# A change to a kernel

A Trainium2 kernel in raw Bass. Each change is traced through the code before it is run; then its result is given, and at the end why.

## The inputs

From the reference program:

~~~python
D_MODEL = 1024
BATCH = 1
SEQ = 1024
DEPTH = 2
N_EVEN = (DEPTH + 1) // 2
N_ODD = DEPTH // 2
DN_ALPHA = (2.0 * DEPTH) ** 0.25
DN_BETA = (8.0 * DEPTH) ** -0.25
RNN_WIDTH = D_MODEL // 2
RNN_HEADS = 8
RNN_HEAD_DIM = RNN_WIDTH // RNN_HEADS
CONV_WIDTH = 4
RG_C = 8.0
MLA_HEADS = 8
MLA_NOPE = 64
MLA_ROPE = 32
MLA_V = 64
MLA_Q_RANK = D_MODEL // 4
MLA_KV_RANK = D_MODEL // 8
MLA_WIDTH = MLA_HEADS * MLA_V
ROPE_THETA = 10000.0
Q_BLOCK = 128
AB_WIDTH = RNN_WIDTH + MLA_WIDTH
AB_IN = RNN_WIDTH + AB_WIDTH + MLA_Q_RANK + MLA_KV_RANK + MLA_ROPE
SSD_INNER = 2 * D_MODEL
SSD_HEAD_DIM = 64
SSD_HEADS = SSD_INNER // SSD_HEAD_DIM
SSD_GROUPS = 4
SSD_STATE = 128
SSD_CHUNK = 128
SSD_CONV_DIM = SSD_INNER + 2 * SSD_GROUPS * SSD_STATE
SSD_IN = SSD_INNER + SSD_CONV_DIM + SSD_HEADS
DEPTH_2 = 1
HEAD_DIM = 64
W_CONV = D_MODEL // 2
W_ATTN = D_MODEL - W_CONV
N_CONV_GROUPS = W_CONV // HEAD_DIM
N_ATTN_HEADS = W_ATTN // HEAD_DIM
CONV_K = 3
D_FF = 4 * D_MODEL
def setup_inputs(seed=0):
    out = dict(first_inputs(seed))
    for name, value in second_inputs(seed + 1).items():
        if name != "x":
            out[name + "_2"] = value
    return out
def setup_inputs(seed=0):
    import zlib
    import numpy as np
    out = dict(_drawn_inputs(seed))
    spreads = {}
    factors = {'ab_gate_a_b': 8.0,
     'ab_gate_x_b': 8.0,
     'mla_q_norm': 8.0,
     'mla_kv_norm': 8.0,
     'ssd_conv_b': 3.063,
     'g_ple_2': 39.678,
     'ab_conv_b': 2.729}
    for name, (base, spread) in spreads.items():
        noise = np.random.default_rng([zlib.crc32(name.encode()), seed]).standard_normal(out[name].shape)
        drawn = base * np.exp(spread * noise) if base else spread * noise
        out[name] = __import__('jax').numpy.asarray(drawn.astype(out[name].dtype))
    for name, factor in factors.items():
        out[name] = (out[name] * factor).astype(out[name].dtype)
    return out
~~~

## The kernel

This version passes the check below. Parts that the changes do not touch are left out, as marked.

~~~python
import concourse.bass as bass
from concourse import mybir
from contextlib import ExitStack
import numpy as np
F32 = mybir.dt.float32
F32R = mybir.dt.float32r
BF16 = mybir.dt.bfloat16
I32 = mybir.dt.int32
ALU = mybir.AluOpType
ACT = mybir.ActivationFunctionType
AX = mybir.AxisListType
P = 128
# ... lines 13 to 19 left out
MLA_H = 8
# ... lines 21 to 57 left out
HEAD_TURNS = [4, 0, 5, 1, 6, 2, 3, 7]
HEAD_ORDER = [0, 1, 2, 4, 5, 6, 3, 7]
HEAD_AFTER = {("cb", 0): 4, ("cc", 1): 0, ("cb", 1): 5, ("cc", 2): 1, ("cb", 2): 6, ("cc", 3): 2, ("cb", 3): 3}
SB_BANK_USE = [use for key in SB_ORDER if key[0] != "k" for use in (key, ("head", HEAD_AFTER.get(key))) if use[1] is not None] + [("head", 7)]
SB_FILL = [
    [(2, 1), (2, 0), (3, 0), (2, 0), (2, 0), (2, 0), (2, 1), (2, 1), (2, 1), (1, 2), (2, 1), (3, 0), (2, 2), (2, 2)],
    [(2, 1), (2, 1), (2, 0), (3, 1), (2, 1), (1, 0), (3, 1), (4, 0), (3, 1), (4, 0), (3, 1), (4, 0), (2, 2), (2, 2)],
    [(2, 1), (2, 1), (2, 0), (3, 1), (2, 1), (1, 0), (3, 1), (4, 0), (3, 1), (4, 0), (3, 1), (4, 0), (2, 2), (2, 2)],
    [(2, 1), (2, 1), (2, 0), (2, 1), (2, 0), (3, 0), (2, 1), (2, 1), (2, 0), (2, 1), (2, 0), (1, 0), (2, 0), (0, 0)]]
SB_STEPS = NU + 2
SB_WIDE = [max(0, j * P - hf * HB) for hf, j in SB_UNITS]
def sb_finished(m, step, place):
    done = 24 + sum(a + b for mm in range(m) for a, b in SB_FILL[mm]) + sum(a + b for a, b in SB_FILL[m][:step])
    done += SB_FILL[m][step][0] if place else 0
    return [SB_ORDER[n] for n in range(done // 8, (done + SB_FILL[m][step][place]) // 8)]
def sb_bank_turn(key):
    return SB_BANK_USE.index(key)
CC_STEPS = []
for _m in range(4):
    for _step in range(SB_STEPS):
        _cbs = [("cb", k[1], None) for k in sb_finished(_m, _step, 0) if k[0] == "cb"]
        _taps = [("tap", _m, d) for d in range(3) if _step > d and ("cu", _m) in sb_finished(_m, _step - d - 1, 0)]
        CC_STEPS += _cbs + _taps if (_m, _step) in HEAD_STEPS else _taps + _cbs
        CC_STEPS += [("cb", k[1], None) for k in sb_finished(_m, _step, 1) if k[0] == "cb"]
def cc_step(kind, m, d=None):
    return CC_STEPS.index((kind, m, d)) + 1
ROOT_PRODUCTS = 5
MIX_PIECES = [0, 0, 1, 0, 1, 0, 1, 0, 0, 1, 0, 0, 1, 1, 1, 1]
DT_STEPS = 23
TWO_PI_PARTS = (6.28125, 0.0019350051879882812, 3.019916050561733e-07)
OUT_UNITS = [(0, None), (1, None)] + [(k, half) for half in range(2) for k in range(2, 8)]
LN1_STEPS = ([("add", None, 1)] + [("add", 0, k) for k in range(2, 8)] + [("mean", 0, None)]
             + [("sub", 0, k) for k in range(4)] + [("add", 1, 2)] + [("sub", 0, k) for k in range(4, 8)]
             + [("add", 1, k) for k in range(3, 8)] + [("mean", 1, None)] + [("sub", 1, k) for k in range(8)])
LAST_SPLITS = [(0, 0), (1, 0), (2, 0), (0, 1), (1, 1), (2, 1), (3, 0), (3, 1)]
LAST_SQUARES = [(0, 0), (1, 0), (0, 1), (1, 1), (2, None), (3, None)]
def last_split(m, half):
    return 4 * (GROUPS - 1) + LAST_SPLITS.index((m, half)) + 1
def last_square(m, half):
    return 4 * (GROUPS - 1) + LAST_SQUARES.index((m, half)) + 1
LAST_GATES = [(6, 0), (7, 0), (6, 1), (7, 1)]
def gate_turn(k, half):
    return 2 * k + half if k < 6 else 12 + LAST_GATES.index((k, half))
def square_turn(k, half):
    return gate_turn(k, half)
def ln1_step(*key):
    return LN1_STEPS.index(key) + 1
def half_cols(half):
    return slice(0, TOK) if half is None else slice(half * HB, (half + 1) * HB)
CONV_PAIR = [0, 1, 2, 0]
MLA_ROWS = [6, 7, 4, 5, 2, 3, 0, 1]
# ... lines 109 to 119 stand in the diff
for _u in range(MLA_H):
    for _i in range(8):
        MLA_RING.append((_i, _u))
        if _u + 1 == MLA_H:
            continue
        if _i == 1:
            MLA_RING.append(("q", _u + 1))
        if _i == 3:
            MLA_RING.append(("k", _u + 1))
            MLA_PARTS.append(("k", _u + 1))
        if _i == 5 and (_u + 1) % VALUE_HEADS == 0:
            MLA_RING += [("v", _u + 1, 0), ("v", _u + 1, 1)]
            MLA_PARTS += [("v", _u + 1, 0), ("v", _u + 1, 1)]
HEAD_PRODUCTS = [_k for _u in range(MLA_H) for _k in [("q", _u)] + [("k", _u), ("v", _u, 0)] * (_u % VALUE_HEADS == 0)]
MLA_TURN = {_key: _n for _n, _key in enumerate(MLA_RING)}
def mla_high(*key):
    return MLA_HIGHS.index(key) + 1
def high_part(*key):
    return 2 + MLA_PARTS.index(key) + 1
def low_done(*key):
    return (1 if key[1] == 0 else 2) + MLA_PARTS.index(key) + 1
def mla_pair(key):
    return (MLA_TURN[key] + 1) % 2
def gate_slab(t):
    return N_GATE + t if t < 6 else N_LAT + 4 + t - 6
def chunk_width(c):
    i, p = MLA_CHUNKS[c]
    return 2 * P * 2 - (P if p == i else 0)
FFN_ORDER = [("up", 0, 0), ("up", 0, 2), ("up", 0, 1), ("up", 0, 3)]
for _b in range(1, FFN_BLOCKS):
    FFN_ORDER += ([("up", _b, 0), ("up", _b, 2)] + [("down", _b - 1, _s) for _s in range(4)]
                  + [("up", _b, 1), ("up", _b, 3)])
FFN_ORDER += [("last", FFN_BLOCKS - 1, _s) for _s in range(4)]
FFN_AT = {_key: N_FFN + _n for _n, _key in enumerate(FFN_ORDER)}
RING = 8
ENTRY, ENTRY_OWNER, FREED = {}, [], {}
_freed = 0
for _key in FFN_ORDER:
    if _key[0] == "last":
        break
    _n, _size = FFN_AT[_key], 4 if _key[0] == "up" else 7
    ENTRY[_n], FREED[_n] = len(ENTRY_OWNER), _freed
    ENTRY_OWNER += [(_n, _i if _i < _size - 1 else None) for _i in range(_size)]
    _freed += _size - 1
for _n in range(N_PLE - 4, NSLAB):
    ENTRY[_n] = len(ENTRY_OWNER)
    ENTRY_OWNER += [(_n, None)] * 4
assert all(ENTRY[_n] % 4 == 0 for _n in range(N_PLE - 4, NSLAB))
DOWN_ADDS = 28 * (FFN_BLOCKS - 1)
LAST_FREED = _freed
BANK = {1: 4, 2: 4, 6: 5, 5: 6, 3: 6, 7: 7, 4: 7}
# ... lines 171 to 194 left out
def program(nc, x_t, pos, w, vec, rows, consts, p_t, out):
    ctx = ExitStack()
    with ctx:
# ... lines 198 to 207 left out
        def region(specs):
            at, got = base[0], []
            for name, shape, dt in specs:
                t, at = place(at, name, shape, dt)
                got.append(t)
# ... lines 213 to 354 left out
        s_slab = sem("slab_done")
        s_evac = [sem("evac_even"), sem("evac_odd")]
# ... lines 357 to 391 left out
        s_tp = sem("mla_chunk_turned")
        s_thi = sem("mla_chunk_hi_made")
# ... lines 394 to 396 left out
        s_add = sem("mla_parts_added")
# ... lines 398 to 532 left out
        def _(pool):
# ... lines 534 to 569 left out
            for u in range(MLA_H):
                if u + 1 < MLA_H:
# ... lines 572 to 576 left out
                if u == MLA_H - 1:
                    pool.wait_ge(s_slab, N_OUT_A)
                    n = N_HEADS + MLA_H - 3
# ... lines 580 to 584 left out
                if u + 3 < MLA_H:
                    head_slab(u + 3)
                elif u + 1 < MLA_H:
                    next_slab(N_HEADS + u + 3)
            for n in range(N_HEADS + MLA_H + 2, N_OUT2 + 2):
# ... lines 590 to 677 left out
        def _(pe):
# ... lines 679 to 761 left out
            def ring_freed(key):
# ... lines 763 to 770 left out
                elif kind == "k":
                    pe.wait_ge(s_kvl, low_done("k", u))
                elif kind == "v":
# ... lines 774 to 810 left out
            def score_rows(u, i):
                j, b = MLA_ROWS[i], 2 * mla_pair((i, u))
                if i == 0:
                    pe.wait_ge(s_mql, u + 1)
                    pe.wait_ge(s_kvl, low_done("k", u))
                ring_freed((i, u))
                for qq, kk in ((QH, KH), (QL, KH), (QH, KL)):
                    for lo in range(0, (j + 1) * P, HB):
                        hi = min(lo + HB, (j + 1) * P)
                        nc.tensor.matmul(PS[:, b + lo // HB, 0:hi - lo], qq[:, u % 2, j * P:(j + 1) * P], kk[:, u % 2, lo:hi],
                                         start=(qq is QH and kk is KH), stop=True, skip_group_check=True)
                nc.tensor.matmul(PS[:, b + j // 4, (j % 4) * P:(j % 4 + 1) * P], ident_b[:, :], negq_b[:, :],
                                 start=False, stop=True, skip_group_check=True).then_inc(s_s, 1)
            def turn_chunk(u, c):
                (i, p), n = MLA_CHUNKS[c], NCH * u + c
                pe.wait_ge(s_sc, 8 * u + 2 * (4 - i))
                if n >= 2:
                    pe.wait_ge(s_tlo, n - 1)
                else:
                    pe.wait_ge(s_kvl, low_done("v", 0, 0))
                at_ = 0
                for kt in (2 * p, 2 * p + 1):
                    for j in (2 * i, 2 * i + 1):
                        if kt <= j:
                            mm = nc.tensor.transpose(PS[:, 4 + n % 2, at_:at_ + P], PB[:, MLA_ROWS.index(j) % 4, kt * P:(kt + 1) * P], CN[:, C_ID, :])
                            at_ += P
                mm.then_inc(s_tp, 1)
            def chunk_values(u, c):
                (i, p), n = MLA_CHUNKS[c], NCH * u + c
                if c == 0:
                    pe.wait_ge(s_kvl, low_done("v", u - u % VALUE_HEADS, 1))
                if c in (0, 7) and u:
                    pe.wait_ge(s_add, 2 * u - (c == 0))
                pe.wait_ge(s_tlo, n + 1)
                b, q0 = 6 + i // 2, i % 2 * 2 * P
                for src in (PTH, PTL):
                    for e in range(2):
                        late = P if e and p == i else 0
                        mm = nc.tensor.matmul(PS[:, b, q0 + late:q0 + 2 * P], value_weights(u, 2 * p + e),
                                              src[:, n % 4, 2 * P * e:2 * P * (e + 1) - late],
                                              start=(c in (0, 7) and e == 0 and src is PTH), stop=True, skip_group_check=True)
                mm.then_inc(s_pv, 1)
            def first_out(tiles):
                for k in tiles:
                    pe.wait_ge(s_ylo, k + 1)
                    mm = product(pair(N_OUT_A % 2), N_OUT_A, XH, XL, [k], 0, range(8))
                return mm
            head_queries(0)
            head_keys(0)
            head_values(0)
            for u in range(MLA_H):
# ... lines 862 to 912 stand in the diff
                for k in tiles:
                    for wt, acts in ((w_hi, (XH, XL)), (w_lo, (XH,))):
                        for a in acts:
                            mm = nc.tensor.matmul(PS[:, 2 * (n % 2) + half, :], wt[:, n % 2, k, :], a[:, k, half_cols(half)],
                                                  start=(k == 0 and wt is w_hi and a is XH), stop=(k == KT - 1 and wt is w_lo))
                return mm
            def half_mean(half):
                ln1["c"].wait(pe, ln1_step("add", half, 7))
                nc.tensor.matmul(PS[:, 4 + half, :], CN[:, C_ONES, :], MU[:, half_cols(half)], start=True, stop=True).then_inc(ln1["cs"].sem, 1)
            def half_sum(half, k):
                ln1["sq"].wait(pe, 8 * half + k + 1)
                nc.tensor.matmul(PS[:, 6 + half, :], CN[:, C_ONES, :], half_place(half, k),
                                 start=(k == 0), stop=(k == KT - 1)).then_inc(ln1["ss"].sem, 1)
            for u in range(2, len(OUT_UNITS)):
                n, half = N_OUT_A + u, OUT_UNITS[u][1]
                take(n)
                if u == 8:
                    half_tiles(n, half, range(4))
                    half_mean(0)
                    half_tiles(n, half, range(4, 8)).then_inc(s_slab, 1)
                elif u == 9:
                    for k in range(KT):
                        mm = half_tiles(n, half, [k])
                        if k == KT - 1:
                            mm.then_inc(s_slab, 1)
                        half_sum(0, k)
                else:
                    half_tiles(n, half, range(8)).then_inc(s_slab, 1)
            def norm_mean(s, total):
                s["c"].wait(pe, 7)
                for half in range(2):
                    mm = nc.tensor.matmul(PS[:, 4 + half, :], CN[:, C_ONES, :], total[:, half * HB:(half + 1) * HB],
                                          start=True, stop=True)
                mm.then_inc(s["cs"].sem, 1)
            def norm_sums(s):
                for k in range(KT):
                    s["sq"].wait(pe, k + 1)
                    for half in range(2):
                        mm = nc.tensor.matmul(PS[:, 6 + half, :], CN[:, C_ONES, :], SQN[:, k % 2, half * HB:(half + 1) * HB],
                                              start=(k == 0), stop=(k == KT - 1))
                    mm.then_inc(s["ss"].sem, 1)
            def square_total(s):
                s["ss"].wait(pe, KT - 1)
                for half in range(2):
                    mm = nc.tensor.matmul(PS[:, 6 + half, :], CN[:, C_ONES, :], ACC[:, half * HB:(half + 1) * HB], start=True, stop=True)
                mm.then_inc(s["cs"].sem, 1)
            pe.wait_ge(s_w_ready, 4 * (N_DT + 1))
            for k in range(KT):
                ln1["lo"].wait(pe, k + 1)
                half_tiles(N_DT, 0, [k])
            half_mean(1)
# ... lines 964 to 1116 left out
            def proj_piece(g):
# ... lines 1118 to 1126 left out
                elif g == 0:
# ... lines 1128 to 1159 left out
            def sb_piece(i, k):
# ... lines 1161 to 1163 left out
                if k == 0:
# ... lines 1165 to 1173 left out
                    elif i > 1:
# ... lines 1175 to 1202 left out
            def sb_suffix(m, t):
# ... lines 1204 to 1208 left out
                elif first:
# ... lines 1210 to 1300 left out
            def up(b, q):
# ... lines 1302 to 1307 left out
                for k in range(KT):
# ... lines 1309 to 1320 left out
                    elif k % 2:
# ... lines 1322 to 1324 left out
            def down(b, s):
                n = FFN_AT["down", b, s]
                e, d = ENTRY[n], 4 * b + s
                for i, j in enumerate(SEVEN):
# ... lines 1329 to 1336 left out
                    elif d:
# ... lines 1338 to 1365 left out
            for kind, b, q in FFN_ORDER:
                if kind == "up":
                    up(b, q)
                elif kind == "down":
# ... lines 1370 to 1406 left out
        def _(act):
# ... lines 1408 to 1417 left out
            for k in range(8):
                if k == 0:
                    act.wait_ge(s_pos, 16)
                elif k == 1 or k % 2 == 0:
# ... lines 1422 to 1427 left out
                elif k == 3:
                    act.dma_start(CN[:, :, :], consts).then_inc(s_const, 16)
                elif k == 4:
# ... lines 1431 to 1467 left out
                n = gate_slab(4 + t)
                act.wait_ge(s_slab, n + 1)
                act.wait_ge(s_yr, t + 1)
                nc.scalar.activation(H[:, 4 + t, :], flat(n % 2), ACT.Silu).then_inc(s_evac[n % 2], 1)
            silu_gate(0)
            silu_gate(1)
            act.wait_ge(s_yr, 4)
            act.dma_start(LR[64:128, 0, :].bitcast(I32), pos.partition_broadcast(64)).then_inc(s_pos, 16)
            for j in range(3):
                n = N_LAT + j
                if j == 0:
                    act.wait_ge(s_tr, 11)
                    nc.scalar.activation(TRIG[64:128, :], AN[64:128, 0, :], ACT.Sin).then_inc(s_sin, 1)
                    act.wait_ge(s_sin, 1)
                act.wait_ge(s_slab, n + 1)
                nc.scalar.activation(CQ[:, j, :], flat(n % 2), ACT.Copy).then_inc(s_evac[n % 2], 1)
                act.wait_ge(s_evac[n % 2], n // 2 + 1)
                if j:
                    act.wait_ge(s_ss, j)
                nc.scalar.activation(SQ[:, 0, :], CQ[:, j, :], ACT.Square).then_inc(s_sq, 1)
            for r in range(2):
                if r == 0:
                    nc.scalar.preload_act_table_set("natural_log_exp_and_others")
                act.wait_ge(s_ss, r + 2)
                inverse_root(LR[:, r, :], flat(2 + r), 256 >> r, EPS6, s_rs, 2 * r, s_rs)
            act.wait_ge(s_kr, 3)
            for b in range(2):
                nc.scalar.activation(KH[64:128, b, :], KF[64:128, :], ACT.Copy).then_inc(s_kvh, 1)
            silu_gate(2)
            act.wait_ge(s_gmm, 8)
            for j in range(3):
                act.wait_ge(s_lat, j + 1)
                nc.scalar.activation(CQH[:, j, :] if j < 2 else CKH[:, :], CQ[:, j, :], ACT.Copy).then_inc(s_lhi, 1)
            silu_gate(3)
            def q_hi(u):
                act.wait_ge(s_qf, u + 1)
                nc.scalar.activation(QH[:, u % 2, :], QL_f[:, u % 2, :], ACT.Copy).then_inc(s_mqh, 1)
            def k_hi(u):
                head_product(act, "k", u)
                nc.scalar.activation(KH[0:64, u % 2, :], flat(mla_pair(("k", u)))[0:64, :], ACT.Copy).then_inc(s_kvh, 1)
            def v_hi(u):
                if u % VALUE_HEADS:
                    return
                for j in range(2):
                    if j == 0:
                        head_product(act, "v", u, 0)
                    else:
                        act.wait_ge(s_slab, N_HEADS + u + 1)
                    for t, at_, h0, h1 in value_places(u):
                        done = nc.scalar.activation(value_part(t, at_, h1 - h0, j, 0), value_bank(u, j, h0, h1), ACT.Copy)
                    done.then_inc(s_kvh, 1)
# ... lines 1519 to 1524 stand in the diff
                row = PB[:, i % 4, 0:(MLA_ROWS[i] + 1) * P]
                act.wait_ge(s_ri, 8 * u + i + 1)
                nc.scalar.activation(row, row, ACT.Copy, scale=SUMS[:, u % 2, i:i + 1]).then_inc(s_sc, 1)
            def chunk_hi(u, c):
                n, wide = NCH * u + c, chunk_width(c)
                act.wait_ge(s_tp, n + 1)
                if n >= 4:
                    act.wait_ge(s_pv, n - 3)
                nc.scalar.activation(PTH[:, n % 4, 0:wide], PS[:, 4 + n % 2, 0:wide], ACT.Copy).then_inc(s_thi, 1)
            def low_part(u, b):
                o = slice(64 * (u % 2), 64 * (u % 2) + 64)
                act.wait_ge(s_pv, NCH * u + (7 if b else NCH))
                if u >= 2:
                    act.wait_ge(s_evac[0], (N_HEADS + 1) // 2 + u // 2)
                nc.scalar.activation(LOW[o, half_cols(b)], PS[64:128, 6 + b, :], ACT.Copy).then_inc(s_thi, 1)
            def gated_hi(k):
                nc.scalar.activation(XH[:, k, :], H[:, k, :], ACT.Copy).then_inc(s_yhi, 1)
            q_hi(0)
            k_hi(0)
            v_hi(0)
            nc.scalar.preload_act_table_set("natural_log_exp_and_others")
            for u in range(MLA_H):
                more = u + 1 < MLA_H
# ... lines 1548 to 1593 stand in the diff
                    n = N_OUT_A + u - 2
                    act.wait_ge(s_evac[n % 2], n // 2 + 1)
# ... lines 1596 to 1602 stand in the diff
            gated_hi(KT - 1)
            for u in range(2, 10):
                x_again(u)
            def norm_squares(s, k):
                if k >= 2:
                    s["ss"].wait(act, k - 1)
                nc.scalar.activation(SQN[:, k % 2, :], H[:, k, :], ACT.Square).then_inc(s["sq"].sem, 1)
            def norm_root(s, eps):
                nc.scalar.preload_act_table_set("natural_log_exp_and_others")
                s["ss"].wait(act, KT)
                inverse_root(RS[:, :], flat(3), D, eps, s["v"].sem, s["v"].base, s["rs"].sem)
            def norm_hi(s, k):
                s["t"].wait(act, k + 1)
                nc.scalar.activation(XH[:, k, :], TN[:, k % 2, :], ACT.Copy).then_inc(s["hi"].sem, 1)
            def norm_act(s, bias=None, split=True, ready=None, keep=False):
                for k in range(KT):
                    if bias:
                        s["c"].wait(act, k + 9)
                    else:
                        ready.wait(act, k + 1)
                    norm_squares(s, k)
                norm_root(s, EPS5 if bias else EPS6)
                for k in range(KT):
                    if not bias:
                        norm_hi(s, k)
                        continue
                    s["t"].wait(act, k + 1)
                    nc.scalar.activation(H[:, k, :], TN[:, k % 2, :], ACT.Identity, bias=col(bias, k)).then_inc(s["h"].sem, 1)
                    if keep:
                        for k_ in (k - 1, k)[k == 0:1 + (k == KT - 1)]:
                            if k_ >= 0:
                                s["h"].wait(act, k_ + 1)
                                act.dma_start(h_kept[k_, :, :], H[:, k_, :]).then_inc(s_hk, 16)
                    if split:
                        s["h"].wait(act, k + 1)
                        nc.scalar.activation(XH[:, k, :], H[:, k, :], ACT.Copy).then_inc(s["hi"].sem, 1)
            def half_square(half, k):
                ln1["c"].wait(act, ln1_step("sub", half, k))
                if k >= 2 + 2 * half:
                    ln1["ss"].wait(act, 8 * half + k - 1 - 2 * half)
                nc.scalar.activation(half_place(half, k), H[:, k, half_cols(half)], ACT.Square).then_inc(ln1["sq"].sem, 1)
            def half_root(half):
                r = RS[:, half_cols(half)]
                ln1["ss"].wait(act, 8 * half + 8)
                nc.scalar.activation(r, PS[:, 6 + half, :], ACT.Ln, scale=1.0 / D, bias=EPS5).then_inc(ln1["v"].sem, 1)
                ln1["v"].wait(act, half + 1)
                nc.scalar.activation(r, r, ACT.Exp, scale=-0.5).then_inc(ln1["rs"].sem, 1)
            def half_out(half, k):
                c = 8 * half + k
                h = H[:, k, half_cols(half)]
                ln1["t"].wait(act, c + 1)
                nc.scalar.activation(h, TN[:, k % 2, half_cols(half)], ACT.Identity, bias=col("ln1_b", k)).then_inc(ln1["h"].sem, 1)
# ... lines 1655 to 1695 left out
            def decays(g, c):
# ... lines 1697 to 1703 left out
                elif c == 2:
                    act.wait_ge(s_cs, 6 * g + 6)
                elif g:
# ... lines 1707 to 1738 left out
            def last_gated():
# ... lines 1740 to 1746 left out
                def squared(m, half=None):
# ... lines 1748 to 1750 left out
                    elif m == 1:
# ... lines 1752 to 1854 left out
            def sb_copies(key):
# ... lines 1856 to 1861 left out
                elif kind == "q":
                    nc.scalar.activation(QHI[:, :], flat(3 if m else 2), ACT.Copy, scale=SB_SCALE).then_inc(s_qh, 1)
                elif kind == "k":
# ... lines 1865 to 2050 left out
        def _(dve):
# ... lines 2052 to 2141 left out
                dve.wait_ge(s_rs, 2 + 2 * (j // 2))
                lat(v.scalar_tensor_tensor(out=CQ[:, j, :], in0=CQ[:, j, :], scalar=col("qn", j) if j < 2 else col("kvn"),
                                           in1=LR[:, j // 2, :], op0=ALU.mult, op1=ALU.mult))
            lat.wait()
            for j in range(3):
                dve.wait_ge(s_lhi, j + 1)
                hi, lo = (CQH[:, j, :], CQL[:, j, :]) if j < 2 else (CKH[:, :], CKL[:, :])
                v.tensor_tensor(lo, CQ[:, j, :], hi.bitcast(F32), ALU.subtract).then_inc(s_llo, 1)
            def key_rope_lo(b):
                dve.wait_ge(s_kvh, b + 1)
                v.tensor_tensor(KL[64:128, b, :], KF[64:128, :], KH_f[64:128, b, :], ALU.subtract).then_inc(s_kvl, 1)
            def q_turned(u):
                head_product(dve, "q", u)
                v.scalar_tensor_tensor(out=QL_f[:, u % 2, :], in0=flat(mla_pair(("q", u))), scalar=MLA_SCALE, in1=TRIG[:, :],
                                       op0=ALU.mult, op1=ALU.mult).then_inc(s_qf, 1)
            def k_lo(u):
                dve.wait_ge(s_kvh, high_part("k", u))
                v.tensor_tensor(KL[0:64, u % 2, :], flat(mla_pair(("k", u)))[0:64, :], KH_f[0:64, u % 2, :], ALU.subtract).then_inc(s_kvl, 1)
            def v_lo(u, halves=range(2)):
                if u % VALUE_HEADS:
                    return
                for j in halves:
                    dve.wait_ge(s_kvh, high_part("v", u, j))
                    for t, at_, h0, h1 in value_places(u):
                        done = v.tensor_tensor(value_part(t, at_, h1 - h0, j, 64), value_bank(u, j, h0, h1),
                                               value_part(t, at_, h1 - h0, j, 0).bitcast(F32), ALU.subtract)
                    done.then_inc(s_kvl, 1)
            def neg_max(u, i):
                dve.wait_ge(s_s, 8 * u + i + 1)
                v.tensor_reduce(NMX[:, u % 2, i:i + 1], flat(mla_pair((i, u)))[:, 0:(MLA_ROWS[i] + 1) * P], AX.X, ALU.max,
                                negate=True).then_inc(s_mx, 1)
            def invert(u, i):
                r = SUMS[:, u % 2, i:i + 1]
                dve.wait_ge(s_e, 8 * u + i + 1)
                v.reciprocal(r, r).then_inc(s_ri, 1)
            def chunk_lo(u, c):
                n, wide = NCH * u + c, chunk_width(c)
                dve.wait_ge(s_thi, mla_high("chunk", u, c))
                v.tensor_tensor(PTL[:, n % 4, 0:wide], PS[:, 4 + n % 2, 0:wide], PTH_f[:, n % 4, 0:wide], ALU.subtract).then_inc(s_tlo, 1)
            def add_low(u, b):
                o, cols_ = slice(64 * (u % 2), 64 * (u % 2) + 64), half_cols(b)
                dve.wait_ge(s_thi, mla_high("low", u, b))
                v.tensor_tensor(LOW[o, cols_], PS[0:64, 6 + b, :], LOW[o, cols_], ALU.add).then_inc(s_add, 1)
            key_rope_lo(0)
            q_turned(0)
            dve.wait_ge(s_mqh, 1)
            v.tensor_tensor(QL[:, 0, :], QL_f[:, 0, :], QH_f[:, 0, :], ALU.subtract).then_inc(s_mql, 1)
            k_lo(0)
            v_lo(0, [0])
            v.memset(SM[:, 5, 0:1], 0.0).then_inc(s_evac[1], MLA_H // 2)
            for u in range(MLA_H):
# ... lines 2193 to 2240 stand in the diff
            v.tensor_tensor(H[:, KT - 1, :], H[:, KT - 1, :], LOW[:, :], ALU.mult).then_inc(s_evac[0], 1)
            dve.wait_ge(s_yhi, KT)
            dve.wait_ge(s_ylo, KT - 1)
            v.tensor_tensor(XL[:, KT - 1, :], H[:, KT - 1, :], XH_f[:, KT - 1, :], ALU.subtract).then_inc(s_ylo, 1)
            def total_up(c, total, k, n):
                if k:
                    dve.wait_ge(s_evac[n % 2], n // 2 + 1)
                    if k > 1:
                        c.wait()
                    c(v.tensor_tensor(total, H[:, 0, :] if k == 1 else total, H[:, k, :], ALU.add))
            centre1 = Tally(dve, ln1["c"].sem)
            def out_unit(u):
                k, half = OUT_UNITS[u]
                n, cols_ = N_OUT_A + u, half_cols(half)
                dve.wait_ge(s_slab, n + 1)
                dve.wait_ge(s_xr[u % 2], 16 * (u // 2 + 1))
                src = flat(n % 2) if half is None else PS[:, 2 * (n % 2) + half, :]
                v.scalar_tensor_tensor(out=H[:, k, cols_], in0=XR[:, u % 2, cols_], scalar=ALPHA, in1=src,
                                       op0=ALU.mult, op1=ALU.add).then_inc(s_evac[n % 2], 1)
                if u:
                    dve.wait_ge(s_evac[n % 2], n // 2 + 1)
                    if u > 1:
                        centre1.wait()
                    centre1(v.tensor_tensor(MU[:, cols_], H[:, 0, :] if u == 1 else MU[:, cols_], H[:, k, cols_], ALU.add))
            def half_centre(half):
                ln1["cs"].wait(dve, half + 1)
                centre1.wait()
                centre1(v.tensor_scalar(MU[:, half_cols(half)], PS[:, 4 + half, :], 1.0 / D, None, ALU.mult)); centre1.wait()
            def half_sub(half, k):
                centre1(v.tensor_tensor(H[:, k, half_cols(half)], H[:, k, half_cols(half)], MU[:, half_cols(half)], ALU.subtract))
            def half_scaled(half, k):
                c, cols_ = 8 * half + k, half_cols(half)
                if k == 0:
                    ln1["rs"].wait(dve, half + 1)
                if k >= 2:
                    ln1["lo"].wait(dve, c - 1)
                v.scalar_tensor_tensor(out=TN[:, k % 2, cols_], in0=H[:, k, cols_], scalar=col("ln1_g", k), in1=RS[:, cols_],
                                       op0=ALU.mult, op1=ALU.mult).then_inc(ln1["t"].sem, 1)
                if k:
                    half_low(half, k - 1)
            def half_low(half, k):
                ln1["hi"].wait(dve, 8 * half + k + 1)
                v.tensor_tensor(XL[:, k, half_cols(half)], H[:, k, half_cols(half)], XH_f[:, k, half_cols(half)],
                                ALU.subtract).then_inc(ln1["lo"].sem, 1)
            for u in range(8):
                out_unit(u)
            half_centre(0)
            for k in range(4):
                half_sub(0, k)
            out_unit(8)
            for k in range(4, 8):
# ... lines 2292 to 2310 left out
            def norm_two(c):
# ... lines 2312 to 2316 left out
                def low(k):
# ... lines 2318 to 2320 left out
                for k in range(KT):
# ... lines 2322 to 2325 left out
                    if k > 1:
                        low(k - 2)
                low(KT - 2)
                low(KT - 1)
# ... lines 2330 to 2552 left out
            def sb_lows(key):
# ... lines 2554 to 2558 left out
                elif kind == "k":
                    dve.wait_ge(s_kh, m + 1)
                    v.tensor_tensor(KLO[:, :], flat(0), KHI[:, :].bitcast(F32), ALU.subtract).then_inc(s_kl, 1)
                elif kind == "cc":
# ... lines 2563 to 2568 left out
                elif kind == "cu":
# ... lines 2570 to 2572 left out
                elif kind == "cb":
# ... lines 2574 to 2883 left out
def _layout(inputs):
# ... lines 2885 to 2896 left out
    out.append(slabs(wa[:, 0:512], 8))
# ... lines 2898 to 2902 left out
    out.append(bd.reshape(1, P, 1024))
    gates = slabs(wa[:, 512:1536], 8)
    out.append(gates[:6])
    out.append(slabs(wa[:, 1536:1792], 8))
    out.append(slabs(wa[:, 1792:1920], 8))
    kr = wa[:, 1920:1952]
    krs = np.concatenate([np.zeros((D, 64), np.float32), kr, kr[:, 16:], kr[:, :16]], 1)
    out.append(slabs(krs, 8))
    out.append(gates[6:])
    uq = f["mla_w_uq"][0].reshape(2, P, MLA_H, 96)
    ukv = f["mla_w_ukv"][0].reshape(P, MLA_H, 128)
    for h in range(MLA_H):
# ... lines 2915 to 2922 left out
        out.append(s.reshape(1, P, 1024))
# ... lines 2924 to 2926 left out
    out.append(slabs(pad(ws[:, 5120:5152], 128), 8))
# ... lines 2928 to 2936 left out
    for g in range(GROUPS):
        out.append(part["z", g])
        if g < GROUPS - 1:
            out += [part["b", g + 1], part["c", g + 1], part["out", g], part["x", g + 1], part["z0", g + 1]]
        else:
            out.append(part["out", g])
    out.append(slabs(f["w_ple_proj_2"][0], 2))
    w2 = f["w_in_2"][0]
    first = {"cb": 0, "cc": 512, "cu": 1024, "q": 1536, "k": 2048, "v": 2560}
    for kind, m in SB_ORDER:
        o = first[kind] + 128 * m
        out.append(slabs(w2[:, o:o + 128], 8))
    out.append(slabs(f["w_out_2"][0], 8))
    up, down = f["w_up_2"][0], f["w_down_2"][0]
    for kind, b, q in FFN_ORDER:
        if kind == "up":
            out.append(slabs(up[:, 512 * b + 128 * q:512 * b + 128 * q + 128], 8))
        else:
            out.append(slabs(down[512 * b:512 * b + 512, 256 * q:256 * q + 256], 4))
    out.append(slabs(f["w_ple_gate_2"][0], 8))
# ... lines 2957 to 3011 left out
~~~

## The check

Each version is built for the chip and then run in the instruction-level simulator with its race detector on. The run must end, and the outputs must be finite and agree with the reference within bounds. A version can fail by a data race, a semaphore race, a deadlock, NaN or inf, wrong values, a read of memory that it has not written, or a refusal by the build. The simulator fills memory that was never written with NaN and refuses most reads of bytes that still belong to an earlier tile.

## Change 1, to the kernel above

~~~diff
--- before.py
+++ after.py
@@ -109,11 +109,15 @@
 MLA_CHUNKS = [(i, p) for i in range(3, -1, -1) for p in range(i + 1)]
 NCH = len(MLA_CHUNKS)
 MLA_HIGHS = []
-for _u in range(MLA_H):
+for _u in range(MLA_H + 1):
     if _u:
-        MLA_HIGHS += [("chunk", _u - 1, 9), ("low", _u - 1, 0)]
-    MLA_HIGHS += [("chunk", _u, _c) for _c in range(9)] + [("low", _u, 1)]
-MLA_HIGHS += [("chunk", MLA_H - 1, 9), ("low", MLA_H - 1, 0)]
+        MLA_HIGHS += [("chunk", _u - 1, 8), ("chunk", _u - 1, 9), ("low", _u - 1, 1)]
+    if _u < MLA_H:
+        MLA_HIGHS += [("chunk", _u, _c) for _c in range(4)]
+    if _u:
+        MLA_HIGHS.append(("low", _u - 1, 0))
+    if _u < MLA_H:
+        MLA_HIGHS += [("chunk", _u, _c) for _c in range(4, 8)]
 VALUE_HEADS = 4
 MLA_RING = [("q", 0), ("k", 0)]
 MLA_PARTS = [("k", 0), ("v", 0, 0), ("v", 0, 1)]
@@ -862,51 +866,58 @@
                 more = u + 1 < MLA_H
                 score_rows(u, 0)
                 if u:
-                    chunk_values(u - 1, 7)
+                    turn_chunk(u - 1, 7)
+                    chunk_values(u - 1, 5)
+                    turn_chunk(u - 1, 8)
                 score_rows(u, 1)
                 if u:
-                    chunk_values(u - 1, 8)
-                    turn_chunk(u - 1, 9)
+                    chunk_values(u - 1, 6)
                 if more:
                     head_queries(u + 1)
                 if u:
-                    chunk_values(u - 1, 9)
+                    turn_chunk(u - 1, 9)
                 score_rows(u, 2)
+                if u:
+                    chunk_values(u - 1, 7)
+                score_rows(u, 3)
                 turn_chunk(u, 0)
                 turn_chunk(u, 1)
-                score_rows(u, 3)
-                chunk_values(u, 0)
-                turn_chunk(u, 2)
                 if more:
                     head_keys(u + 1)
+                if u:
+                    chunk_values(u - 1, 8)
+                    chunk_values(u - 1, 9)
+                turn_chunk(u, 2)
+                chunk_values(u, 0)
+                score_rows(u, 4)
+                turn_chunk(u, 3)
                 chunk_values(u, 1)
-                turn_chunk(u, 3)
-                score_rows(u, 4)
+                score_rows(u, 5)
+                turn_chunk(u, 4)
                 chunk_values(u, 2)
-                turn_chunk(u, 4)
-                score_rows(u, 5)
-                chunk_values(u, 3)
                 turn_chunk(u, 5)
                 if more:
                     head_values(u + 1)
+                chunk_values(u, 3)
+                score_rows(u, 6)
+                turn_chunk(u, 6)
+                score_rows(u, 7)
                 chunk_values(u, 4)
-                turn_chunk(u, 6)
-                score_rows(u, 6)
-                chunk_values(u, 5)
-                turn_chunk(u, 7)
-                score_rows(u, 7)
-                chunk_values(u, 6)
-                turn_chunk(u, 8)
             u = MLA_H - 1
+            turn_chunk(u, 7)
+            chunk_values(u, 5)
             take(N_OUT_A)
             pe.wait_ge(s_e, 8 * MLA_H)
+            first_out([0])
+            turn_chunk(u, 8)
+            chunk_values(u, 6)
+            first_out([1])
+            turn_chunk(u, 9)
             chunk_values(u, 7)
-            turn_chunk(u, 9)
-            first_out([0])
+            first_out([2])
             chunk_values(u, 8)
-            first_out([1])
             chunk_values(u, 9)
-            first_out(range(2, 8)).then_inc(s_slab, 1)
+            first_out(range(3, 8)).then_inc(s_slab, 1)
             take(N_OUT_A + 1)
             product(pair((N_OUT_A + 1) % 2), N_OUT_A + 1, XH, XL).then_inc(s_slab, 1)
             def half_tiles(n, half, tiles):
@@ -1519,6 +1530,10 @@
             def exponentials(u, i):
                 kend = (MLA_ROWS[i] + 1) * P
                 act.wait_ge(s_mx, 8 * u + i + 1)
+                if i >= 4:
+                    act.wait_ge(s_tp, NCH * u + (4 if i < 6 else 7))
+                elif u:
+                    act.wait_ge(s_tp, NCH * u - (1 if i < 2 else 0))
                 nc.scalar.activation(PB[:, i % 4, 0:kend], flat(mla_pair((i, u)))[:, 0:kend], ACT.Exp, bias=NMX[:, u % 2, i:i + 1],
                                      accum_out=SUMS[:, u % 2, i:i + 1]).then_inc(s_e, 1)
             def divide(u, i):
@@ -1548,46 +1563,49 @@
                 if u == 0:
                     gated_hi(0)
                 exponentials(u, 0)
-                if u == 0:
+                if u:
+                    divide(u - 1, 7)
+                    chunk_hi(u - 1, 8)
+                else:
                     gated_hi(1)
                 divide(u, 0)
+                exponentials(u, 1)
                 if u:
                     chunk_hi(u - 1, 9)
-                exponentials(u, 1)
+                    low_part(u - 1, 1)
                 divide(u, 1)
+                if u == 0:
+                    gated_hi(2)
+                exponentials(u, 2)
+                chunk_hi(u, 0)
+                chunk_hi(u, 1)
+                exponentials(u, 3)
+                if more:
+                    k_hi(u + 1)
+                divide(u, 2)
+                chunk_hi(u, 2)
+                divide(u, 3)
+                chunk_hi(u, 3)
                 if u:
                     low_part(u - 1, 0)
-                else:
-                    gated_hi(2)
-                chunk_hi(u, 0)
-                exponentials(u, 2)
-                chunk_hi(u, 1)
-                exponentials(u, 3)
-                chunk_hi(u, 2)
-                divide(u, 2)
-                if more:
-                    k_hi(u + 1)
-                divide(u, 3)
-                chunk_hi(u, 3)
                 exponentials(u, 4)
                 chunk_hi(u, 4)
                 exponentials(u, 5)
                 chunk_hi(u, 5)
+                divide(u, 4)
                 if more:
                     v_hi(u + 1)
-                divide(u, 4)
-                divide(u, 5)
-                chunk_hi(u, 6)
                 if u == 0:
                     gated_hi(3)
                 exponentials(u, 6)
+                divide(u, 5)
+                chunk_hi(u, 6)
+                exponentials(u, 7)
                 chunk_hi(u, 7)
-                exponentials(u, 7)
                 divide(u, 6)
-                divide(u, 7)
-                chunk_hi(u, 8)
-                low_part(u, 1)
             u = MLA_H - 1
+            divide(u, 7)
+            chunk_hi(u, 8)
             def x_again(u):
                 k, half = OUT_UNITS[u]
                 if u >= 2:
@@ -1596,7 +1614,9 @@
                 act.dma_start(XR[:, u % 2, half_cols(half)], x_t[k, :, half_cols(half)]).then_inc(s_xr[u % 2], 16)
             x_again(0)
             x_again(1)
+            u = MLA_H - 1
             chunk_hi(u, 9)
+            low_part(u, 1)
             low_part(u, 0)
             act.wait_ge(s_evac[(N_OUT_A - 1) % 2], (N_OUT_A - 1) // 2 + 1)
             act.wait_ge(s_ylo, KT - 1)
@@ -2193,48 +2213,53 @@
                 more = u + 1 < MLA_H
                 neg_max(u, 0)
                 if u:
-                    add_low(u - 1, 1)
+                    invert(u - 1, 7)
+                    chunk_lo(u - 1, 7)
                 else:
                     v_lo(0, [1])
                 invert(u, 0)
                 neg_max(u, 1)
                 if u:
-                    chunk_lo(u - 1, 9)
+                    chunk_lo(u - 1, 8)
                 invert(u, 1)
                 if more:
                     q_turned(u + 1)
                 if u == 0:
                     key_rope_lo(1)
                 neg_max(u, 2)
+                if u:
+                    chunk_lo(u - 1, 9)
+                neg_max(u, 3)
+                if u:
+                    add_low(u - 1, 1)
+                invert(u, 2)
                 chunk_lo(u, 0)
-                neg_max(u, 3)
+                invert(u, 3)
                 chunk_lo(u, 1)
-                invert(u, 2)
-                if u:
-                    add_low(u - 1, 0)
-                chunk_lo(u, 2)
-                invert(u, 3)
-                neg_max(u, 4)
                 if more:
                     k_lo(u + 1)
+                chunk_lo(u, 2)
+                neg_max(u, 4)
                 chunk_lo(u, 3)
                 neg_max(u, 5)
                 chunk_lo(u, 4)
                 invert(u, 4)
-                chunk_lo(u, 5)
                 invert(u, 5)
                 if more:
                     v_lo(u + 1)
                 neg_max(u, 6)
+                chunk_lo(u, 5)
+                neg_max(u, 7)
+                if u:
+                    add_low(u - 1, 0)
+                invert(u, 6)
                 chunk_lo(u, 6)
-                neg_max(u, 7)
-                chunk_lo(u, 7)
-                invert(u, 6)
-                invert(u, 7)
-                chunk_lo(u, 8)
             u = MLA_H - 1
+            invert(u, 7)
+            chunk_lo(u, 7)
+            chunk_lo(u, 8)
+            chunk_lo(u, 9)
             add_low(u, 1)
-            chunk_lo(u, 9)
             add_low(u, 0)
             dve.wait_ge(s_add, 2 * MLA_H)
             dve.wait_ge(s_evac[0], (N_HEADS + 1) // 2 + MLA_H // 2 - 1)
~~~

### Trace

1. Hunks in order.
- `MLA_HIGHS`: new order of ACT's `s_thi` increments; it feeds `mla_high`, used by `chunk_lo` and `add_low`.
- PE loop and tail: `turn_chunk` (banks 4/5, `s_tp`) and `chunk_values` (banks 6/7, `s_pv`) moved; five to seven calls per head slip into the next head; `first_out` (banks 2 and 3) interleaved with the last chunks.
- `exponentials`: new `s_tp` waits before PB slot `i % 4` is written.
- ACT loop and tail: `divide`, `chunk_hi`, `low_part`, `k_hi` moved; `u = MLA_H - 1` repeated.
- DVE loop and tail: `invert`, `chunk_lo`, `add_low`, `k_lo` moved.

2. Constants. `MLA_CHUNKS` gives c0-3 = (3,0..3), c4-6 = (2,0..2), c7-8 = (1,0..1), c9 = (0,0), so `NCH` = 10. `MLA_ROWS` puts i=3 on row turns 0,1 (PB slots 0,1), i=2 on turns 2,3 (slots 2,3), i=1 on turns 4,5 (slots 0,1) and i=0 on turns 6,7 (slots 2,3).

3. Does `MLA_HIGHS` match ACT? The list for head 0 is c0..c7. For head 1 it is (0,8), (0,9), low(0,1), (1,0..3), low(0,0), (1,4..7). ACT in trip 1 issues `chunk_hi(u - 1, 8)`, `chunk_hi(u - 1, 9)`, `low_part(u - 1, 1)`, chunks 0,1,2,3, `low_part(u - 1, 0)`, chunks 4,5,6,7. The list's end is (7,8), (7,9), low(7,1), low(7,0), and the tail issues exactly those. The total is 96 entries, as before. Every index agrees.

4. Other counters' order. PE turns go 7', 8', 9', 0..6 (a prime marks head u-1), values go 5'..9', 0..4, and the tails finish 7-9 and 5-9. DVE lows go 7', 8', 9', 0..6, tail 7, 8, 9. `invert` and `divide` go 7', 0..6, tail 7. `add_low` goes (u-1,1) then (u-1,0), so counts 2u-1 and 2u fit `pe.wait_ge(s_add, 2 * u - (c == 0))`. All are monotone in the indices that the waits use.

5. Can an exponential overwrite a PB row still to be transposed? The chunk turns now run later, so this is a real question.
- Turns 4,5 overwrite slots 0,1, read by c0-3; they wait `NCH*u + 4`.
- Turns 6,7 overwrite slots 2,3, read by c4-6; they wait `NCH*u + 7`.
- Turns 0,1 of the next head overwrite turns 4,5, read by c7-8; they wait 10u-1, which is turn 8' done.
- Turns 2,3 overwrite turns 6,7, read by c9; they wait 10u.

Each bound covers the last turn that reads the slot, and each turn waited on `s_sc`, so the earlier in-place divide is covered too.

6. Banks 4/5 and PTH/PTL. `turn_chunk` n waits `s_tlo` n-1, so chunk n-2 on the same bank has been read by ACT and then DVE. `chunk_hi` n waits `s_pv` n-3, so slot n%4 is free; `chunk_lo` n waits for that `chunk_hi`. The PSUM page of the Trainium skill says that two engines on one bank and quadrant at once raise a collision, reads included. Within one chunk, ACT and DVE meet on one bank through `mla_high`, which orders them.

7. Banks 6/7. `low_part(u-1, 1)` waits `s_pv` 10(u-1)+7, after c6', the last writer of bank 7. PE may then write c7'-c9' to bank 6, a different bank. c0 reopens bank 7 after `s_add` 2u-1, and c7 reopens bank 6 after 2u. Start flags stay on c0 and c7, whose zero region is the whole bank; c4 (bank 7) and c9 (bank 6) find bits clear in their columns and overwrite, since `first_mm` clears the bank. c4 still follows c0 and c9 still follows c7. Accumulation holds.

8. Does the pipeline lock? Middle trip, first third.
- PE: S0, T7', V5', T8', S1, V6', Q, T9', S2, V7', S3, T0, T1, K.
- ACT: E0 needs T8'. T8' needs divide 5' (done) and lo6', the last DVE call of the previous trip. lo6' needs hi6', before E7'. E0 therefore runs.
- hi7' stands at ACT's end of trip u-1 and needs T7', which PE issues after S0 of trip u. S0 needs E6', ahead of hi7'; T7' needs divide 5' and lo5'. No cycle.
- DVE: M0, invert 7', lo7', invert 0, M1, lo8', invert 1. divide 7' needs invert 7'; hi8' needs T8' and V4'. T9' needs divide 7' and lo7'. E2 needs T9', and PE issues T9' before S2.

9. Second third. hi0 needs T0, which needs divide 1 and lo8'; hi1 needs T1, which needs lo9'. DVE issues lo9' between M2 and M3, and its hi9' is before E2. E3 follows hi1, and M3 needs only S3, whose ring slot was freed by `q_turned`. T2 needs lo0; DVE reaches it after M3, `add_low(u-1,1)` and invert 2, which need S3, low(u-1,1) and E2. hi2 needs V8', issued just after K; K's ring slot was freed by E2. hi3 needs T3, after S4, which needs E3. E4 needs T3. All resolve.

10. Last third. S5 needs `k_lo`, ahead of M4 on DVE. hi4 needs T4 (divide 3, lo2) and V0. T5 needs lo3. E6 needs T6, issued between S6 and S7; T6 needs divide 3 and lo4. M7 needs S7, whose slot needs E5, or `v_lo(4)` at u=3. At u=3, T5 precedes the value products and hi5 precedes `v_hi`, so nothing waits backwards. `MLA_RING`'s order S0 S1 q S2 S3 k S4 S5 v S6 S7 is kept by PE.

11. First trip, u=0: exponentials 0-3 take no new wait; T0, T1 use the `s_kvl` path; `v_lo(0,[1])`, `key_rope_lo(1)`, `k_lo(1)` keep the count order 4, 5, 6 that `low_done` expects. `gated_hi` 0..3 keep their order.

12. Do V chunks read new values at u=3? c3 now follows `head_values(4)`. `value_weights` and `value_places` are left out. Chunks 4-9 of head 3 already followed it before, reading k-tiles 0-5, which span both halves j that `v_hi` writes, so a shared buffer would already have been corrupted. The printed lines show no new overlap.

13. Tail. `first_out([0])` follows `pe.wait_ge(s_e, 64)`; E7 precedes hi7, so it does not hang on later turns. Banks 0-3 are then free. T8 needs divide 5 and lo6; T9 divide 7 and lo7; V7 needs `s_add` 14, from trip 7. DVE's tail (invert 7, lo 7, 8, 9, adds) matches. `x_again(0)` now precedes the `low_part(7,1)` wait on `s_pv` 77; XR's placement is left out, so an alias cannot be judged. Tiles 0-2 of XH/XL come with `s_ylo`.

14. `low_part`'s LOW reuse: `s_evac[0]` is still awaited and the writes come later than before. The gate on Pool is left out, but `add_low(1,0)` ends in trip 2 and low(2,1) runs in trip 3, so the order stays open.

15. Forecast: no fault found in the printed lines. The riskiest access is E0/E1 of the next head writing PB slots 0,1 before c7, c8 were turned; `act.wait_ge(s_tp, NCH * u - (1 if i < 2 else 0))` closes it. The unprinted XR and value placements are the remaining doubt. A pass is expected.

Verdict before the run: it passes the check (chance of passing: 87 in 100).

### Result

The version passed the check. It also gave the right result on a Trainium2 chip.

## Why change 1 passed

A near version failed with a data race:

~~~text
RaceCondition: Single-core race (core 0)
WRITE(mla_low_part_72) without proper synchronization with prior op WRITE(mla_low_part_72) which is DVE instruction #349, but this WRITE is only synchronized with DVE instructions through #347.
Prior Instruction I-20221 : DVE TensorTensor wait:S[mla_chunk_hi_made]>=96 out=[dt.float32@mla_low_part_72_set+65536:[[1024, 64], [1, 512]]] in=[dt.float32@PS_set+3072:[[4096, 64], [1, 512]], dt.float32@mla_low_part_72_set+65536:[[1024, 64], [1, 512]]] op=AluOpType.add  update:S[mla_parts_added]++1
[cut]
~~~

From that version to this one:

~~~diff
--- before.py
+++ after.py
@@ -1607,7 +1607,4 @@
             divide(u, 7)
             chunk_hi(u, 8)
-            chunk_hi(u, 9)
-            low_part(u, 1)
-            low_part(u, 0)
             def x_again(u):
                 k, half = OUT_UNITS[u]
@@ -1618,5 +1615,7 @@
             x_again(0)
             x_again(1)
+            u = MLA_H - 1
             chunk_hi(u, 9)
+            low_part(u, 1)
             low_part(u, 0)
             act.wait_ge(s_evac[(N_OUT_A - 1) % 2], (N_OUT_A - 1) // 2 + 1)
~~~

The easiest place to break is ACT's tail. `add_low` waits for `mla_high("low", u, b)`, and the new `MLA_HIGHS` has 8 × 12 = 96 entries ending (7,8), (7,9), low(7,1), low(7,0). ACT must raise `s_thi` in that order, once each.

The passing tail does so: `chunk_hi(u, 8)`, then after the `x_again` calls `chunk_hi(u, 9)`, `low_part(u, 1)`, `low_part(u, 0)`. These are counts 93 to 96, and `add_low(u, 0)` follows the only `low_part(7, 0)`.

The near version issued chunk 9 and both lows before `x_again`, then chunk 9 and low 0 again, making 98. The message's DVE add waits `S[mla_chunk_hi_made]>=96`, reads PS at 3072 = 6 × 512 (bank 6), and writes partitions 64 to 127, columns 0 to 511: `add_low(7, 0)`. The first `low_part(7, 0)` releases it. The unnamed second writer is likely the repeated `low_part(7, 0)`. Its waits are `s_pv` and `s_evac[0]`, neither raised by that add, so the two writes to `LOW` are unordered. The rule, that two engines' writes to the same bytes need synchronization between them, comes from the message.

The restated `u = MLA_H - 1` changes nothing, since the `u` of `x_again` is local.

The trace in hindsight. Step 3 decided it: it matched ACT's tail with the list's end, 96 entries, exactly where the near version repeated calls. Step 5 rightly closed the PB hazard.

False words:
- Step 1: "five to seven calls per head slip into the next head". Eight do: turns 7, 8, 9 and values 5 to 9.
- Step 8: "hi7' stands at ACT's end of trip u-1". `divide(u, 6)` follows it; the absence of a cycle still holds, because T7' needs divide 5' and lo5', not divide 6'.

Steps 8 to 10 rest on the left-out body of `ring_freed` for slot frees, step 12 on `value_weights` and `value_places`, step 13 on XR's placement, and step 14 on Pool's gate. The pass settles these doubts for the simulator, and the separate chip run gave the right result.

To carry over. When calls that raise a counted semaphore move between a loop and its tail, list every issued call against the table that numbers them, and check that none is issued twice: a repeated `low_part` rewrites `LOW` after its consumer has been released.
